# A change to a kernel

A Trainium2 kernel in raw Bass. Each change is traced through the code before it is run; then its result is given, and at the end why.

## The inputs

From the reference program:

~~~python
D_MODEL = 1024
BATCH = 1
SEQ = 1024
DEPTH = 1
BLOCK = 128
HEAD_DIM = 64
A_HEADS = 4
A_QK = 32
A_V = 2 * A_QK
B_QHEADS = 4
B_KVHEADS = 2
B_WINDOW = 128
C_PATTERNS = ((128, 1), (512, 4), (2048, 16))
C_HEADS = 4
D_HEADS = 4
D_TOPK_MAX = 256
IDX_HEADS = 8
IDX_DIM = 32
REL_BUCKETS = 32
REL_MAX_DIST = 2048
A_BIAS0 = 0
B_BIAS0 = A_BIAS0 + A_HEADS
C_BIAS0 = B_BIAS0 + B_QHEADS
D_BIAS0 = C_BIAS0 + len(C_PATTERNS) * C_HEADS
N_BIAS_HEADS = D_BIAS0 + D_HEADS
N_BRANCH = 4
BRANCH_WIDTH = 256
N_EXPERTS = 16
N_GROUPS = 4
EXPERTS_PER_GROUP = N_EXPERTS // N_GROUPS
TOP_K = 2
GROUP_SCORE_TOPK = 2
D_FF_EXPERT = 256
MOE_BLOCK = 128
DEEPNORM_ALPHA = (2 * DEPTH) ** 0.25
DEEPNORM_BETA = (8 * DEPTH) ** -0.25
IN_WIDTH = sum(w for _, w in IN_SPLITS)
kernel_name = 'hybrid_gated_four_mixer_deepnorm_moe'
_drawn_inputs = setup_inputs
def setup_inputs(seed: int = 0) -> dict:
    key = jax.random.key(seed)
    ks = jax.random.split(key, 21)
    L, D, E, F = DEPTH, D_MODEL, N_EXPERTS, D_FF_EXPERT
    def nrm(k, shape, s):
        return jax.random.normal(k, shape, jnp.float32) * s
    return {
        'x': nrm(ks[0], (BATCH, SEQ, D), 1.0),
        'c': nrm(ks[1], (BATCH, D), 1.0),
        'rel_table': nrm(ks[2], (REL_BUCKETS, N_BIAS_HEADS), 0.5),
        'w_router': nrm(ks[3], (D, E), D ** -0.5),
        'b_router': nrm(ks[4], (E,), 0.01),
        'w_ada': nrm(ks[5], (L, D, 6 * D), 0.1 * D ** -0.5),
        'b_ada': nrm(ks[6], (L, 6 * D), 0.01),
        'w_in': nrm(ks[7], (L, D, IN_WIDTH), D ** -0.5),
        'a_lambda_q': nrm(ks[8], (L, 2, A_QK), 0.1),
        'a_lambda_k': nrm(ks[9], (L, 2, A_QK), 0.1),
        'a_subln_g': 1.0 + nrm(ks[10], (L, A_V), 0.01),
        'b_sinks': nrm(ks[11], (L, B_QHEADS), 0.5),
        'w_branch': nrm(ks[12], (L, N_BRANCH, BRANCH_WIDTH, D), BRANCH_WIDTH ** -0.5),
        'w_out': nrm(ks[13], (L, D, D), DEEPNORM_BETA * D ** -0.5),
        'ln1_g': 1.0 + nrm(ks[14], (L, D), 0.01),
        'ln1_b': nrm(ks[15], (L, D), 0.01),
        'w_exp_gate': nrm(ks[16], (L, E, D, F), D ** -0.5),
        'w_exp_up': nrm(ks[17], (L, E, D, F), D ** -0.5),
        'w_exp_down': nrm(ks[18], (L, E, F, D), DEEPNORM_BETA * F ** -0.5),
        'ln2_g': 1.0 + nrm(ks[19], (L, D), 0.01),
        'ln2_b': nrm(ks[20], (L, D), 0.01),
    }
def setup_inputs(seed=0):
    import zlib
    import numpy as np
    out = dict(_drawn_inputs(seed))
    spreads = {}
    factors = {'a_subln_g': 7.229, 'b_sinks': 23.08, 'ln2_g': 32.247, 'ln2_b': 33.487}
    for name, (base, spread) in spreads.items():
        noise = np.random.default_rng([zlib.crc32(name.encode()), seed]).standard_normal(out[name].shape)
        drawn = base * np.exp(spread * noise) if base else spread * noise
        out[name] = __import__('jax').numpy.asarray(drawn.astype(out[name].dtype))
    for name, factor in factors.items():
        out[name] = (out[name] * factor).astype(out[name].dtype)
    return out
~~~

## The kernel

This version passes the check below. Parts that the changes do not touch are left out, as marked.

~~~python
import math
from contextlib import ExitStack
import numpy as np
import concourse.bass as bass
from concourse import mybir
F32 = mybir.dt.float32
ALU = mybir.AluOpType
ACT = mybir.ActivationFunctionType
AX = mybir.AxisListType
P = 128
D = 1024
S = 1024
KT = D // P
NT = S // P
HALF = 512
HD = 64
NE = 16
FF = 256
NB = 2 * S // P + NE - 1
ALPHA = 2.0 ** 0.25
EPS = 1e-5
LAM0 = 0.8 - 0.6 * math.exp(0.0)
TOPK = 256
MASKED = -1.0e30
TAKEN = -3.0e38
LOWEST = -3.4e38
SPLITS = (("a_q", 256), ("a_k", 256), ("a_v", 256), ("b_q", 256), ("b_k", 128), ("b_v", 128),
          ("c_q", 768), ("c_k", 768), ("c_v", 768), ("d_q", 256), ("d_k", 64), ("d_v", 64),
          ("i_q", 256), ("i_k", 32), ("i_w", 8), ("gate", 4096))
COL = {}
for _n, _w in SPLITS:
    COL[_n] = sum(w for _, w in SPLITS[:len(COL)])
IN_WIDTH = sum(w for _, w in SPLITS)
TABLES = (("A", 0, 1024, 1023, 1, 1023), ("B", 4, 256, 255, 1, 127), ("C0", 8, 256, 255, 1, 128),
          ("C1", 12, 256, 255, 4, 128), ("C2", 16, 128, 127, 8, 127), ("D", 20, 1024, 1023, 1, 1023))
TAB_OFF, _o = {}, 0
for _t in TABLES:
    TAB_OFF[_t[0]] = _o
    _o += _t[2] + P
TAB_W = _o
def table_constants():
    onehot = np.zeros((32, TAB_W), np.float32)
    mask = np.zeros((4, TAB_W), np.float32)
    for name, _, width, d0, dil, most in TABLES:
# ... lines 45 to 60 left out
    return dict(before=(p[:, None] < p[None, :]).astype(np.float32), ones=np.ones((P, P), np.float32),
                iota_row=np.broadcast_to(p, (P, P)).copy(),
                token_id=(p[:, None] + P * np.arange(NT, dtype=np.float32)[None, :]), onehot=onehot, tabmask=mask, headsel=sel.reshape(4, 256), blockones=blockones,
                ident=np.eye(P, dtype=np.float32), causal=tri, iota=iota)
N_TAB = sum(-(-(x[2] + P) // HALF) for x in TABLES)
def build(nc, t, out, scratch):
    ctx = ExitStack()
    with ctx:
        def sb(name, shape, dt=F32):
            return ctx.enter_context(nc.sbuf_tensor(name, shape, dt))
        def sem(name):
            return ctx.enter_context(nc.semaphore(name))
        KB = 256
        uT_ = sb("uT", [P, KT, S])
        oT_ = sb("oT", [P, 4, 2, S])
        ring_ = sb("ring", [P, 2, KT * HALF])
        qkv_ = sb("qkv", [P, 32 * KB])
        strips_ = sb("strips", [P, 30 * KB])
        SR = sb("SR", [P, 4, S])
        PT = sb("PT", [P, 2, S])
# ... lines 81 to 86 left out
        badaT = sb("badaT", [P, 48])
        modT = sb("modT", [P, 48])
        cT = sb("cT", [P, 2, KT])
        lamq = sb("lamq", [32, 2, 2])
# ... lines 91 to 112 left out
        ring = [ring_[:, i, :].rearrange("p (k n) -> p k n", k=KT) for i in range(2)]
        qT = qkv_[:, 0:2 * S].rearrange("p (a s) -> p a s", a=2)
        kT = qkv_[:, 2 * S:4 * S].rearrange("p (a s) -> p a s", a=2)
        V = qkv_[:, 4 * S:6 * S].rearrange("p (t n) -> p t n", t=NT)
# ... lines 117 to 129 left out
        pb = [ctx.enter_context(nc.psum_tensor(f"pb{i}", [P, HALF], F32)) for i in range(2)]
        psS = [ctx.enter_context(nc.psum_tensor(f"psS{i}", [P, S], F32)) for i in range(2)]
        psT = ctx.enter_context(nc.psum_tensor("psT", [P, S], F32))
        XG, XT, YB = (qkv_[:, 2 * i * S:2 * (i + 1) * S].rearrange("p (r s) -> p r s", r=2) for i in range(3))
        SIG, HN, HT = (qkv_[:, 6 * S + i * HALF:6 * S + (i + 1) * HALF].rearrange("p (r s) -> p r s", r=2) for i in range(3))
        before, ones, iota_row = (SR[:, 3, i * P:(i + 1) * P] for i in range(3))
# ... lines 136 to 139 left out
        small = strips_[:, 6 * S + 11 * P:6 * S + 12 * P]
        pair = [(psT[:, 0:HALF], psT[:, HALF:S]), (pb[0][:], pb[1][:])]
        const_in = sem("const_in")
        x_in = sem("x_in")
        piece_step, piece_summed = sem("piece_step"), sem("piece_summed")
        vecs_in, vecs_T, c_ready = sem("vecs_in"), sem("vecs_T"), sem("c_ready")
        w_landed = [sem("w_landed0"), sem("w_landed1")]
        ada_used = sem("ada_used")
        ada_summed = sem("ada_summed")
        w_used = sem("w_used")
        cond_ready = sem("cond_ready")
        lam_ops = sem("lam_ops")
        lam_sum = sem("lam_sum")
        lam_exp = sem("lam_exp")
        mod_sum = sem("mod_sum")
        mod_ready = sem("mod_ready")
        out_ready, out_taken = sem("out_ready"), sem("out_taken")
        tab_ready, tab_taken, tab_out = sem("tab_ready"), sem("tab_taken"), sem("tab_out")
        stripD_in = sem("stripD_in")
        ada_in = [sem("ada_in0"), sem("ada_in1")]
        shifted_out = sem("shifted_out")
        strip_in, stripAD_in = sem("strip_in"), sem("stripAD_in")
        scores_ready, scores_taken = sem("scores_ready"), sem("scores_taken")
# ... lines 163 to 200 left out
        silu_ready, pool_step, gather_go = sem("silu_ready"), sem("pool_step"), sem("gather_go")
        phase = sem("phase")
        dve_step, act_step = sem("dve_step"), sem("act_step")
        w = t["w_in"][0]
        def ada(c):
            return [(t["w_ada"][0], HALF * c, HALF, 0)]
        chunks = [ada(c) for c in range(4)]
        chunks.append([(w, COL["i_q"], 256, 0)] + [(w, COL["i_k"], 32, 256 + 32 * r) for r in range(4)]
                      + [(w, COL["i_w"], 8, 384)])
        PROJ = {}
        WITH_ADA = ("C0", "C1", "C2", "A")
        def branch_chunks(name, q, k, v):
            PROJ[name] = len(chunks)
            chunks.append([(w, q, 256, 0)] + k)
            chunks.append([v])
        bk, dk = COL["b_k"], COL["d_k"]
        branch_chunks("B", COL["b_q"], [(w, bk, 64, 256), (w, bk, 64, 320), (w, bk + 64, 64, 384),
# ... lines 218 to 223 left out
        ORDER = ("B", "C0", "C1", "C2", "A", "D")
        VCOLS = {"A": 256, "B": 128, "C0": 256, "C1": 256, "C2": 256, "D": 64}
        KCOLS = {"A": 2, "B": 2, "C0": 2, "C1": 2, "C2": 2, "D": 1}
        BASE = {"B": 0, "C0": 32, "C1": 64, "C2": 96, "A": 128, "D": 192}
        N_IDX = 8 * (NT - 2)
        def units(name):
            for j in range(NT):
                for h in range(4):
                    if name in "AD":
                        yield h, j, 0, j + 1
                    elif name == "C1":
                        yield h, j, j - j % 2, j + 1
                    elif name == "C2":
                        yield h, j, j, j + 1
                    else:
                        yield h, j, max(0, j - 1), j + 1
        def pt_banks(k0, k1):
            return -(-(k1 - k0) // 4)
# ... lines 242 to 247 left out
        def bias_strip(name, h, n):
            if name in "AD":
                return stripAD[:, h, S - n:S]
            if name == "B":
                return stripB[:, h, 256 - n:256]
            g = int(name[1])
            return stripC[g][:, h, 256 - n:256] if g < 2 else stripC[g][:, h, 0:P]
        def idx_tile(j):
            at = sum((i + 1) * P for i in range(2, j))
            return isel[:, at:at + (j + 1) * P]
        def tile_tokens(ap, name, j):
            if name == "C1":
                return ap.rearrange("p (a r) -> p r a", r=4)[:, j // 2, (j % 2) * P:(j % 2) * P + P]
            if name == "C2":
                return ap.rearrange("p (a r) -> p r a", r=8)[:, j, :]
            return ap[:, j * P:(j + 1) * P]
        def half_in_order(dst, src, name, hf):
            if name in ("C1", "C2"):
                r = 4 if name == "C1" else 8
                n = HALF // r
                return (dst.rearrange("p (r a) -> p r a", r=r)[:, :, hf * n:(hf + 1) * n],
                        src.rearrange("p (a r) -> p r a", r=r))
            return dst[:, hf * HALF:(hf + 1) * HALF], src
        def rows_to_tokens(dst, src, name, hf):
            if name in ("C1", "C2"):
                r = 4 if name == "C1" else 8
                return (dst.rearrange("p (a r) -> p r a", r=r)[:, hf * r // 2:(hf + 1) * r // 2, :],
                        src.rearrange("p (r a) -> p r a", r=r // 2))
            return dst[:, hf * HALF:(hf + 1) * HALF], src
        RAW = {"A": 0, "B": 1, "C0": 2, "C1": 0, "C2": 3, "D": 3}
        def stand(eng, n):
            eng.drain().then_inc(phase, 1)
            eng.wait_ge(phase, 5 * n)
# ... lines 281 to 283 left out
        picked = strips_[:, 6 * S + 7 * P:6 * S + 8 * P]
        earlier = PT[:, 1, 0:(NT + 1) * NE]
        topw, rank, blk, moved = (PT[:, 1, 2 * P + 2 * NT * i:2 * P + 2 * NT * (i + 1)] for i in range(4))
        blk_sum = PT[:, 1, 3 * P:3 * P + NB]
        blk_new = PT[:, 1, 3 * P + 32:3 * P + 32 + NB]
        blk_tmp = PT[:, 1, 3 * P + 64:3 * P + 64 + NB]
        blk_cmp = PT[:, 1, HALF:HALF + NB * NE].rearrange("p (b e) -> p b e", e=NE)
        ada_acc = oT_[:, 0, :, :].rearrange("p a s -> p (a s)")
        ada_w = [PT[:, i, :].rearrange("p (k n) -> p k n", n=P) for i in range(2)]
        onehot = SR[0:32, :, :].rearrange("p r s -> p (r s)")[:, 0:TAB_W]
        relt = PT[0:32, 0, 0:24]
        bcols = SR[:, 0:2, :].rearrange("p r (c n) -> p (r c n)", n=64)
        fac = [SR[0:4, g, :] for g in range(3)]
        fmax = SR[0:4, 3, :]
        fden = [PT[0:4, 0, :], PT[0:4, 1, :], bm[0:4, 0, :]]
        N_CONST = 12
        vecs = PT[0:56, 1, HALF:HALF + P]
        down_all = isel[:, 0:4 * S].rearrange("p (r n) -> p r n", r=2)
        def refill(b):
            return not isinstance(b, int) or b >= 2
        def blocks(eng, step_of):
            step_of(0, 0, 0)
            step_of(1, 1, 1)
            step_of(2, 0, 2)
            step_of(3, 1, 3)
            with eng.Fori(2, NB // 2) as i:
                step_of(i * 2, 0, 2)
                step_of(i * 2 + 1, 1, 3)
            step_of(NB - 1, 0, NB - 1)
        OUTS = {"A": 16 + 6 + NT + 32 + 5 * (8 + NT + 32)}
        ADA_AT = {name: 16 + 6 + NT + 8 * i + (i + 1) * (8 + NT + 32) for i, name in enumerate(WITH_ADA)}
        def strip(eng, dst, name, h, s):
            width = {x[0]: x[2] for x in TABLES}[name]
            c0 = TAB_OFF[name] + P - 1
            src = scratch["shifted"][h, 0:P * (TAB_W + P)].rearrange("(p n) -> p n", p=P)[:, c0:c0 + width]
            eng.dma_start(dst, src).then_inc(s, 16)
        block = ctx.enter_context(nc.Block())
        @block.sync
        def _(sp):
            def chunk(n):
                if 2 <= n < 6:
                    sp.wait_ge(ada_used, n - 1)
                elif n >= 6:
                    sp.wait_ge(w_used, n - 5)
                for src, c0, wd, at in chunks[n]:
                    sp.dma_start(ring[n % 2][:, :, at:at + wd],
                                 src[:, c0:c0 + wd].rearrange("(k p) n -> p k n", p=P)).then_inc(w_landed[n % 2], 16)
            chunk(0)
            chunk(1)
            for n in range(2, 5):
                chunk(n)
            sp.wait_ge(tab_taken, N_TAB)
            sp.dma_start(scratch["gtab"], isel[0:4, 0:TAB_W]).then_inc(tab_out, 16)
            sp.wait_ge(tab_out, 16)
            for h in range(4):
                sp.dma_start(scratch["shifted"][h, 0:P * (TAB_W + P + 1)].rearrange("(p n) -> p n", p=P)[:, 0:TAB_W],
                             scratch["gtab"][h:h + 1, :].broadcast_to([P, TAB_W])).then_inc(shifted_out, 16)
            chunk(5)
            sp.wait_ge(shifted_out, 64)
            for h in range(4):
                strip(sp, stripB[:, h, :], "B", h, strip_in)
                for g in range(3):
                    strip(sp, stripC[g][:, h, :], f"C{g}", h, strip_in)
                strip(sp, stripAD[:, h, :], "A", h, stripAD_in)
            for n in range(6, PROJ["C0"] + 2):
                chunk(n)
            for i, name in enumerate(WITH_ADA):
                for m in range(8):
                    sp.wait_ge(out_ready, ADA_AT[name] + max(0, 2 * m - 2))
                    if name == "A" and m == 0:
                        sp.wait_ge(norm_taken, 4 + 24)
                    c0 = 2 * D + (8 * i + m) * P
                    sp.dma_start(ada_w[m % 2], t["w_ada"][0][:, c0:c0 + P].rearrange("(k p) n -> p k n", p=P)
                                 ).then_inc(ada_in[m % 2], 16)
                for n in range(PROJ[name] + 2, PROJ[name] + 4):
                    chunk(n)
            stand(sp, 1)
            sp.wait_ge(gcols_out, 32)
            for r, src in enumerate((scratch["gates"][0:1, :], t["ln1_g"], t["ln1_b"],
                                     scratch["gates"][1:2, :], t["ln2_g"], t["ln2_b"])):
                sp.dma_start(rows[:, r, :], src.broadcast_to([P, D])).then_inc(rows_in, 16)
            for d in range(KT):
                if d >= 2:
# ... lines 367 to 417 left out
        def _(pe):
# ... lines 419 to 425 left out
            last_pt = {0: 0, 1: 0}
            def landed(n):
                pe.wait_ge(w_landed[n % 2], 16 * sum(len(chunks[i]) for i in range(n % 2, n + 1, 2)))
            def bank():
                if n_out >= 2:
                    pe.wait_ge(out_taken, n_out - 1)
                return pb[n_out % 2]
            def norm_bank():
                if n_norm >= 2:
                    pe.wait_ge(norm_taken, n_norm - 1)
                return psT[:, (n_norm % 2) * HALF:(n_norm % 2 + 1) * HALF]
            pe.wait_ge(vecs_in, 48)
            nc.tensor.transpose(psT[:, 0:56], vecs, ident[0:56, 0:56]).then_inc(vecs_T, 1)
            pe.wait_ge(const_in, 16 * N_CONST)
            n = 0
            for name, h0, width, *_ in TABLES:
                for c in range(0, width + P, HALF):
                    wd = min(HALF, width + P - c)
                    if n >= 2:
                        pe.wait_ge(tab_taken, n - 1)
                    at = TAB_OFF[name] + c
                    mm(psS[n % 2][0:4, 0:wd], PT[0:32, 0, h0:h0 + 4], onehot[:, at:at + wd],
                       start=True, stop=True).then_inc(tab_ready, 1)
                    n += 1
            pe.wait_ge(lam_ops, 1)
            mm(psT[:, HALF:HALF + 2], PT[0:32, 1, 0:P], PT[0:32, 1, P:P + 2], start=True, stop=True).then_inc(lam_sum, 1)
            for m in range(2 * KT):
                if m % 4 == 0:
                    pe.wait_ge(ada_summed, m // 4 + 1)
                last = mm(psT[:, m:m + 1], ada_acc[:, m * P:(m + 1) * P], ones_col[:], start=True, stop=True)
            last.then_inc(mod_sum, 1)
            pe.wait_ge(x_in, 16 * NT)
            for k in range(KT):
                for hf in range(2):
                    o = bank()
                    for q in range(4):
                        last = nc.tensor.transpose(o[:, q * P:(q + 1) * P], xn[:, 4 * hf + q, k * P:(k + 1) * P], ident[:])
                    last.then_inc(out_ready, 1)
                    n_out += 1
            pe.wait_ge(out_taken, n_out)
            def project_T(n, cols, with_ada=False):
                nonlocal n_out, n_ada
                for c in range(cols):
                    for hf in range(2):
                        o = bank()
                        for k in range(KT):
                            last = mm(o[:], ring[n % 2][:, k, c * P:(c + 1) * P], uT[:, k, hf * HALF:(hf + 1) * HALF],
                                      start=(k == 0), stop=(k == KT - 1))
                        last.then_inc(out_ready, 1)
                        n_out += 1
                        if with_ada:
                            i = n_ada % 2
                            pe.wait_ge(piece_summed, n_ada + 1)
                            mm(bank()[:, 0:1], ada_w[i][:, 0, :], ones_col[:], start=True, stop=True).then_inc(out_ready, 1)
                            n_out += 1
                            n_ada += 1
            def project_V(n, name, cols, at=0):
                nonlocal n_out
                for j in range(NT):
                    o = bank()
                    for k in range(KT):
                        last = mm(o[:, 0:cols], tile_tokens(uT[:, k, :], name, j), ring[n % 2][:, k, at:at + cols],
                                  start=(k == 0), stop=(k == KT - 1))
                    last.then_inc(out_ready, 1)
                    n_out += 1
            landed(4)
            project_T(4, 3)
            project_V(4, "I", 8, 384)
            pe.drain().then_inc(w_used, 1)
            pe.wait_ge(out_taken, n_out)
            for j in range(2, NT):
                for h in range(8):
                    if s >= 2:
                        pe.wait_ge(relu_taken, s - 1)
                    r = 32 * (h % 4)
                    for c in range(0, (j + 1) * P, HALF):
                        wd = min(HALF, (j + 1) * P - c)
                        last = mm(psS[s % 2][:, c:c + wd], qT[r:r + 32, h // 4, j * P:(j + 1) * P],
                                  ikT[r:r + 32, c:c + wd], start=True, stop=True)
                    last.then_inc(scores_ready, 1)
                    s += 1
            pe.wait_ge(relu_taken, s)
            for name in ORDER:
                n = PROJ[name]
                landed(n)
                project_T(n, 2 + KCOLS[name], name in WITH_ADA)
                pe.drain().then_inc(w_used, 1)
                landed(n + 1)
                project_V(n + 1, name, VCOLS[name])
                pe.drain().then_inc(w_used, 1)
                pe.wait_ge(out_taken, n_out)
                todo = list(units(name))
# ... lines 518 to 551 left out
                def weigh_values(i):
                    nonlocal n_out
                    h, j, k0, k1 = todo[i]
                    u = ORDER.index(name) * 32 + i
                    pe.wait_ge(pT_copied, BANKS[BASE[name] + (2 * i if name == "A" else i)])
                    o = bank()
                    vh = {"B": h // 2, "D": 0}.get(name, h)
                    for q in range(k0, k1):
                        last = mm(o[0:64, 0:P], V[:, q, vh * HD:(vh + 1) * HD],
                                  PT[:, u % 2, (q - k0) * P:(q - k0 + 1) * P], start=(q == k0), stop=(q == k1 - 1))
                    last.then_inc(out_ready, 1)
                    n_out += 1
# ... lines 564 to 582 left out
                if name == "C2":
# ... lines 584 to 593 left out
                    for g in range(3):
                        for pr in range(2):
                            for hf in range(2):
                                mm(norm_bank(), hsel[:, pr, :], fac[g][:, hf * HALF:(hf + 1) * HALF],
                                   start=True, stop=True).then_inc(norm_ready, 1)
                                n_norm += 1
                if name == "A":
                    for i in range(4):
                        pe.wait_ge(sq_ready, i + 1)
                        mm(norm_bank(), bones[:], bm[:, i % 2, 0:HALF], start=True, stop=True).then_inc(norm_ready, 1)
                        n_norm += 1
                if n_norm:
# ... lines 606 to 629 left out
            def to_vT(j):
                nonlocal n_out
                pe.wait_ge(x1_ready, j + 1)
                for hf in range(2):
                    o = bank()
                    for q in range(4):
                        k = 4 * hf + q
                        last = nc.tensor.transpose(o[:, q * P:(q + 1) * P], x1[:, j, k * P:(k + 1) * P], ident[:])
                    last.then_inc(out_ready, 1)
                    n_out += 1
# ... lines 640 to 662 left out
            mm(pb[0][:, 0:P], ones, earlier[:, 0:P], start=False, stop=True)
            mm(pb[0][:, P:P + NE], ones, earlier[:, P:P + NE], start=True, stop=True).then_inc(ranks, 1)
            pe.wait_ge(hots_ready, 1)
            for c in range(2 * NT):
# ... lines 667 to 670 left out
            def rows_T(b, r, least):
                pe.wait_ge(xg_in[r], (b // 2 + 1) * 16 if isinstance(b, int) else b * 8 + (16 - 8 * r))
                if refill(b + 1):
                    pe.wait_ge(xt_taken, b)
                for k in range(KT):
                    last = nc.tensor.transpose(psT[:, k * P:(k + 1) * P], XG[:, r, k * P:(k + 1) * P], ident[:])
                last.then_inc(xt_ready, 1)
            def pe_slot(b):
                return bass.ds(pe.value_load(block_slot[0:1, bass.ds(b, 1)], min_val=0, max_val=1), 1)
            def gate_up(b, r, slot):
                pe.wait_ge(e_in[r], (b // 2 + 1) * 48 if isinstance(b, int) else b * 24 + (48 - 24 * r))
                pe.wait_ge(xt_taken, b + 1)
                if refill(b):
                    pe.wait_ge(ht_taken, b - 1)
                for k in range(KT):
                    last = mm(pb[r][:], XT[:, r, k * P:(k + 1) * P], ring_[:, slot, k * HALF:(k + 1) * HALF],
                              start=(k == 0), stop=(k == KT - 1))
                last.then_inc(gu_ready, 1)
            def hidden_T(b, r):
                pe.wait_ge(h_ready, b + 1)
                for f in range(2):
                    last = nc.tensor.transpose(pb[r][:, f * P:(f + 1) * P], HN[:, r, f * P:(f + 1) * P], ident[:])
                last.then_inc(ht_ready, 1)
            def down(b, r, slot):
                pe.wait_ge(ht_taken, b + 1)
                if refill(b):
                    pe.wait_ge(yb_ready, b - 1)
                for c in range(2):
                    for f in range(2):
                        last = mm(psS[r][:, c * HALF:(c + 1) * HALF], HT[:, r, f * P:(f + 1) * P],
                                  down_all[:, slot, f * S + c * HALF:f * S + (c + 1) * HALF], start=(f == 0), stop=(f == 1))
                last.then_inc(down_ready, 1)
            def pe_block(b, r, least):
                slot = pe_slot(b)
                slot_before = pe_slot(b - 1) if least >= 1 else None
                if least < NB - 1:
                    rows_T(b + 1, 1 - r, least + 1)
                gate_up(b, r, slot)
                if least >= 1:
                    down(b - 1, 1 - r, slot_before)
                hidden_T(b, r)
# ... lines 712 to 715 left out
        def _(act):
            fn = nc.scalar.activation
            n_out = n_self = n_pt = n_vT = 0
            def take(dst, src, scale=1.0, bias=None):
                nonlocal n_out
                act.wait_ge(out_ready, n_out + 1)
                if bias is None:
                    ins = fn(dst, src, ACT.Copy, scale=scale)
                else:
                    ins = fn(dst, src, ACT.Identity, scale=scale, bias=bias)
                ins.then_inc(out_taken, 1)
                n_out += 1
            def nxt():
                return pb[n_out % 2]
# ... lines 730 to 732 left out
            for a, b in ((lamq[:, 0, :], t["a_lambda_q"][0].rearrange("m d -> d m")),
# ... lines 734 to 739 left out
                         (sink[:], t["b_sinks"][0:1, :].broadcast_to([P, 4]))):
                act.dma_start(a, b, allow_slow_non_contiguous=True).then_inc(const_in, 16)
            for j in range(NT):
                act.dma_start(xn[:, j, :], t["x"][0, j * P:(j + 1) * P, :]).then_inc(x_in, 16)
            act.wait_ge(c_ready, 1)
            fn(cT[:, 1, :], cT[:, 0, :], ACT.Exp, scale=-1.0).then_inc(act_step, 1)
            act.wait_ge(mod_ready, 1)
            for k in range(KT):
                for hf in range(2):
                    take(uT[:, k, hf * HALF:(hf + 1) * HALF], nxt()[:], scale=modT[:, 8 + k:9 + k], bias=modT[:, k:k + 1])
            act.wait_ge(lam_sum, 1)
            fn(lam[:, 0:2], psT[:, HALF:HALF + 2], ACT.Exp).then_inc(lam_exp, 1)
            for c in range(3):
                for hf in range(2):
# ... lines 754 to 758 left out
            for j in range(2, NT):
                for h in range(8):
                    act.wait_ge(scores_ready, s + 1)
                    if s >= 4:
                        act.wait_ge(relu_used, s - 3)
                    fn(SR[:, s % 4, 0:(j + 1) * P], psS[s % 2][:, 0:(j + 1) * P], ACT.Relu).then_inc(relu_taken, 1)
                    s += 1
            for name in ORDER:
# ... lines 767 to 777 left out
                def exps(i):
                    h, j, k0, k1 = todo[i]
                    n = (k1 - k0) * P
                    for m in range(2 if name == "A" else 1):
                        a = BASE[name] + (2 * i + m if name == "A" else i)
                        act.wait_ge(biased, a + 1)
                        fn(SR[:, a % 4, 0:n], SR[:, a % 4, 0:n], ACT.Exp, bias=negm[:, a:a + 1],
                           accum_out=den[:, a:a + 1]).then_inc(probs_ready, 1)
                def copy_probs(i):
# ... lines 787 to 793 left out
                    for b, c in enumerate(range(k0, k1, 4)):
                        wd = (min(c + 4, k1) - c) * P
                        act.wait_ge(pT_ready, n_pt + 1)
                        fn(PT[:, u % 2, b * HALF:b * HALF + wd], psT[:, b * HALF:b * HALF + wd], ACT.Copy).then_inc(pT_copied, 1)
                        n_pt += 1
                def take_output(i):
                    h, j, k0, k1 = todo[i]
                    dst = tile_tokens(oT[:, RAW[name], h // 2, :], name, j)
                    take(dst[(h % 2) * 64:(h % 2) * 64 + 64], nxt()[0:64, 0:P])
# ... lines 803 to 817 left out
                if name == "A":
                    for i in range(4):
                        act.wait_ge(ms_ready, i + 1)
                        fn(bm[:, i % 2, 0:HALF], bm[:, i % 2, 0:HALF], ACT.Sqrt, bias=epsc[:]).then_inc(rms_ready, 1)
            act.wait_ge(mod_ready, 2)
            for r, c0 in ((0, 16), (1, 40)):
                act.dma_start(scratch["gates"][r].rearrange("(k p) -> p k", p=P), modT[:, c0:c0 + 8],
                              allow_slow_non_contiguous=True).then_inc(gcols_out, 16)
            stand(act, 1)
            for n in range(4 * KT):
                act.wait_ge(gate_ready, n + 1)
                if n >= 4:
                    act.wait_ge(proj_taken, n - 3)
                fn(SR[:, n % 4, :], psS[n % 2][:], ACT.Sigmoid).then_inc(sig_ready, 1)
            stand(act, 2)
            def take_vT(j):
                nonlocal n_out
                for hf in range(2):
                    act.wait_ge(out_ready, n_out + 1)
                    for q in range(4):
                        k = 4 * hf + q
                        ins = fn(vT[:, k, j * P:(j + 1) * P], pb[n_out % 2][:, q * P:(q + 1) * P], ACT.Identity,
                                 scale=modT[:, 32 + k:33 + k], bias=modT[:, 24 + k:25 + k])
                    ins.then_inc(out_taken, 1)
                    n_out += 1
# ... lines 843 to 852 left out
            def take_rows(b, r, least):
                act.wait_ge(xt_ready, b + 1)
                if refill(b):
                    act.wait_ge(gu_ready, b - 1)
                for k in range(KT):
                    ins = fn(XT[:, r, k * P:(k + 1) * P], psT[:, k * P:(k + 1) * P], ACT.Identity,
                             scale=modT[:, 32 + k:33 + k], bias=modT[:, 24 + k:25 + k])
                ins.then_inc(xt_taken, 1)
            def store_results(b, r):
                act.wait_ge(yb_ready, b + 1)
                act.dma_start(scratch["yb"][bass.ds(b * P, P), :] if not isinstance(b, int) else
                              scratch["yb"][b * P:(b + 1) * P, :], YB[:, r, :]).then_inc(yb_out[r], 16)
# ... lines 865 to 884 left out
        def _(pool):
            pool.wait_ge(cond_ready, 1)
            for m in range(32):
                piece = ada_w[m % 2]
                pool.wait_ge(ada_in[m % 2], 16 * (m // 2 + 1))
                nc.gpsimd.tensor_tensor(piece, piece, cT[:, 1, :].unsqueeze(2).broadcast_to([P, KT, P]), ALU.mult
                                        ).then_inc(piece_step, 1)
                for i, n in enumerate((4, 2, 1)):
                    pool.wait_ge(piece_step, 3 * m + i + 1)
                    nc.gpsimd.tensor_tensor(piece[:, 0:n, :], piece[:, 0:n, :], piece[:, n:2 * n, :], ALU.add
                                            ).then_inc(piece_step if n > 1 else piece_summed, 1)
            pool.wait_ge(a_biased, 1)
            for h in range(4):
                strip(pool, stripAD[:, h, :], "D", h, stripD_in)
            pool.wait_ge(stripD_in, 64)
            n = 0
            for j in range(2, NT):
                pool.wait_ge(sel_ready, j - 1)
                for h in range(4):
                    if n >= 2:
                        pool.wait_ge(biased, BASE["D"] + 8 + n - 1)
                    elif n == 0:
                        pool.wait_ge(norm_taken, 4 + 24 + 4)
                        pool.wait_ge(sum_done, 2)
                    wd = (j + 1) * P
                    nc.gpsimd.tensor_tensor(bm[:, n % 2, 0:wd], stripAD[:, h, S - wd:S], idx_tile(j), ALU.add
                                            ).then_inc(bm_ready, 1)
                    n += 1
            stand(pool, 1)
            stand(pool, 2)
            stand(pool, 3)
            pool.wait_ge(x1_out, 16 * NT)
            pool.wait_ge(slots_ready, 1)
            def gather_rows(b, r, least):
                if refill(b):
                    pool.wait_ge(xt_ready, b - 1)
                idx = slot_idx[:, b:b + 1] if isinstance(b, int) else slot_idx[:, bass.ds(b, 1)]
                nc.gpsimd.tensor_copy(slot_now[:, r:r + 1], idx).then_inc(pool_step, 1)
                pool.wait_ge(pool_step, b + 1)
                pool.sem_inc(gather_go, 1)
                nc.gpsimd.indirect_dma_start(XG[:, r, :], None, scratch["x1"],
                                             bass.IndirectOffsetOnAxis(ap=slot_now[:, r:r + 1], axis=0)
                                             ).then_inc(xg_in[r], 16)
            blocks(pool, gather_rows)
            pool.wait_ge(yb_out[0], 16 * (NB // 2 + 1))
            pool.wait_ge(yb_out[1], 16 * (NB // 2))
            for c in range(2 * NT):
                j, m = c // 2, c % 2
                if c >= 4:
                    pool.wait_ge(y_added, c // 2 - 1)
                nc.gpsimd.indirect_dma_start(picks[:, c % 4, :], None, scratch["yb"],
                                             bass.IndirectOffsetOnAxis(ap=dest_idx[:, 8 * m + j:8 * m + j + 1], axis=0)
                                             ).then_inc(pick_in[c % 4], 16)
        @block.vector
        def _(dve):
            v = nc.vector
            n_self = 0
            def step(ins):
                nonlocal n_self
                n_self += 1
                ins.then_inc(dve_step, 1)
                dve.wait_ge(dve_step, n_self)
            v.memset(epsc[:], EPS)
            v.memset(ones_col[:], 1.0)
            dve.wait_ge(vecs_T, 1)
            v.tensor_copy(badaT[:], psT[:, 0:48])
            v.tensor_copy(cT[:, 0, :], psT[:, 48:56]).then_inc(c_ready, 1)
            dve.wait_ge(act_step, 1)
            step(v.tensor_scalar(cT[:, 1, :], cT[:, 1, :], 1.0, None, ALU.add))
            step(v.reciprocal(cT[:, 1, :], cT[:, 1, :]))
            v.tensor_tensor(cT[:, 1, :], cT[:, 1, :], cT[:, 0, :], ALU.mult).then_inc(cond_ready, 1)
            dve.wait_ge(cond_ready, 1)
            for n in range(4):
                acc = ada_acc[:, n * HALF:(n + 1) * HALF]
                dve.wait_ge(w_landed[n % 2], 16 * (n // 2 + 1))
                step(v.tensor_scalar(acc, ring[n % 2][:, 0, :], cT[:, 1, 0:1], None, ALU.mult))
                for k in range(1, KT):
                    step(v.scalar_tensor_tensor(acc, ring[n % 2][:, k, :], cT[:, 1, k:k + 1], acc, ALU.mult, ALU.add))
                dve.sem_inc(ada_used, 1)
                dve.sem_inc(ada_summed, 1)
            dve.wait_ge(const_in, 16 * N_CONST)
            v.memset(PT[0:32, 1, 0:P], 1.0)
            v.tensor_tensor(PT[0:32, 1, P:P + 2], lamq[:, 0, :], lamq[:, 1, :], ALU.mult).then_inc(lam_ops, 1)
            n = 0
            for name, h0, width, *_ in TABLES:
                for c in range(0, width + P, HALF):
                    wd = min(HALF, width + P - c)
                    at = TAB_OFF[name] + c
                    dve.wait_ge(tab_ready, n + 1)
                    v.tensor_tensor(isel[0:4, at:at + wd], psS[n % 2][0:4, 0:wd], isel[0:4, at:at + wd], ALU.add
                                    ).then_inc(tab_taken, 1)
                    n += 1
            dve.wait_ge(mod_sum, 1)
            step(v.tensor_tensor(modT[:, 0:16], psT[:, 0:16], badaT[:, 0:16], ALU.add))
            v.tensor_scalar(modT[:, 8:16], modT[:, 8:16], 1.0, None, ALU.add).then_inc(mod_ready, 1)
            dve.wait_ge(lam_exp, 1)
            step(v.tensor_tensor(lam[:, 2:3], lam[:, 1:2], lam[:, 0:1], ALU.subtract))
            step(v.tensor_scalar(lam[:, 3:4], lam[:, 2:3], -LAM0, None, ALU.add))
            step(v.tensor_scalar(subg[:], subg[:], 1.0 - LAM0, None, ALU.mult))
            dve.wait_ge(tab_out, 16)
            s = 0
            for j in range(2, NT):
                acc = idx_tile(j)
                wd = (j + 1) * P
                for h in range(8):
                    dve.wait_ge(relu_taken, s + 1)
                    if h == 0:
                        ins = v.tensor_scalar(acc, SR[:, s % 4, 0:wd], iw[:, j, 0:1], None, ALU.mult)
                    else:
                        ins = v.scalar_tensor_tensor(acc, SR[:, s % 4, 0:wd], iw[:, j, h:h + 1], acc, ALU.mult, ALU.add)
                    ins.then_inc(relu_used, 1)
                    s += 1
                    dve.wait_ge(relu_used, s)
                step(v.tensor_tensor(acc[:, j * P:], acc[:, j * P:], causal[:], ALU.add))
            def top_k(j, r0=0, r1=TOPK // 8):
                acc = idx_tile(j)
                for _ in range(r0, r1):
                    step(v.max(top8[:], acc))
                    step(v.match_replace(acc, top8[:], acc, TAKEN))
                if r1 == TOPK // 8:
                    v.tensor_scalar(acc, acc, TAKEN, MASKED, ALU.not_equal, ALU.mult).then_inc(sel_ready, 1)
            n_norm = n_diff = 0
            def norm_src():
                nonlocal n_norm
                dve.wait_ge(norm_ready, n_norm + 1)
                n_norm += 1
                return psT[:, ((n_norm - 1) % 2) * HALF:((n_norm - 1) % 2 + 1) * HALF]
            TOPS = {"B": ((2,), (3, 0, 16)), "C0": ((3, 16), (4,)), "C1": ((5,),), "C2": ((6,),), "A": ((7,),), "D": ()}
            for name in ORDER:
# ... lines 1014 to 1019 left out
                if name == "D":
                    step(v.tensor_tensor(modT[:, 16:48], modT[:, 16:48], badaT[:, 16:48], ALU.add))
                    for c0 in (16, 32):
                        step(v.tensor_scalar(modT[:, c0:c0 + 8], modT[:, c0:c0 + 8], 1.0, None, ALU.add))
                    v.tensor_scalar(modT[:, 40:48], modT[:, 40:48], 1.0, None, ALU.add).then_inc(mod_ready, 1)
                    dve.wait_ge(stripD_in, 64)
                for i, (h, j, k0, k1) in enumerate(units(name)):
                    wd = (k1 - k0) * P
                    maps = 2 if name == "A" else 1
                    for m in range(maps):
# ... lines 1030 to 1042 left out
                        dve.wait_ge(scores_taken, a + 1)
                        v.tensor_scalar(negm[:, a:a + 1], mx[:, a:a + 1], -1.0, None, ALU.mult).then_inc(biased, 1)
                    if name == "A":
                        if i == 31:
# ... lines 1047 to 1073 left out
                if name == "C2":
                    for g in range(3):
                        for st in (fac[g], fden[g]):
                            for hf in range(2):
                                dst, src = rows_to_tokens(st, norm_src()[0:4, :], f"C{g}", hf)
                                v.tensor_copy(dst, src).then_inc(norm_taken, 1)
                    dve.wait_ge(norm_taken, n_norm)
                    step(v.tensor_tensor(fmax, fac[0], fac[1], ALU.max))
# ... lines 1082 to 1133 left out
            def layer_norm(dst, tmp, r, n):
                for hf in range(2):
                    ins = v.bn_stats(stats[:, 0, hf, :], tmp[:, hf * HALF:(hf + 1) * HALF])
                    step(ins)
                step(v.bn_aggr(mv[:, 0, :], stats[:, 0, :, :].rearrange("p a b -> p (a b)")))
                dve.sem_inc(var_ready, 1)
                dve.wait_ge(sd_ready, n + 1)
                step(v.reciprocal(sd[:, 1:2], sd[:, 0:1]))
                step(v.tensor_scalar(dst, tmp, mv[:, 0, 0:1], sd[:, 1:2], ALU.subtract, ALU.mult))
                step(v.tensor_tensor(dst, dst, rows[:, r, :], ALU.mult))
                return v.tensor_tensor(dst, dst, rows[:, r + 1, :], ALU.add)
            dve.wait_ge(rows_in, 96)
            tmp = SR[:, 2, :]
            for j in range(NT):
                dve.wait_ge(y_ready, j + 1)
                v.tensor_tensor(tmp, psS[j % 2][:], rows[:, 0, :], ALU.mult).then_inc(y_taken, 1)
                dve.wait_ge(y_taken, j + 1)
                dve.wait_ge(xr_in[j % 2], 16 * (j // 2 + 1))
# ... lines 1152 to 1157 left out
            R = [route[:, i] for i in range(11)]
# ... lines 1159 to 1177 left out
            def first_best(mask, vals, n, tmp_):
                iot = iota[:, 0:n].unsqueeze(1).broadcast_to([P, NT, n])
                spread = c1.unsqueeze(2).broadcast_to([P, NT, n])
                step(v.tensor_reduce(c1, vals, AX.X, ALU.max))
                step(v.tensor_tensor(tmp_, vals, spread, ALU.is_equal))
                step(v.tensor_tensor(tmp_, tmp_, iot, ALU.mult))
                step(v.tensor_reduce(c1, tmp_, AX.X, ALU.min))
                step(v.tensor_tensor(mask, iot, spread, ALU.is_equal))
# ... lines 1186 to 1256 left out
            def results(b, r, least):
                dve.wait_ge(down_ready, b + 1)
                if refill(b):
                    dve.wait_ge(yb_out[r], b // 2 * 16 if isinstance(b, int) else b * 8 - 8 * r)
                v.tensor_copy(YB[:, r, :], psS[r][:]).then_inc(yb_ready, 1)
            def dve_block(b, r, least):
                dve.wait_ge(gsig_ready, b + 1)
                v.tensor_tensor(SIG[:, r, :], pb[r][:, 0:FF], SIG[:, r, :], ALU.mult).then_inc(silu_ready, 1)
                dve.wait_ge(silu_ready, b + 1)
                if refill(b):
                    dve.wait_ge(ht_ready, b - 1)
                v.tensor_tensor(HN[:, r, :], pb[r][:, FF:2 * FF], SIG[:, r, :], ALU.mult).then_inc(h_ready, 1)
                if least >= 1:
                    results(b - 1, 1 - r, least - 1)
# ... lines 1271 to 1285 left out
_INS = ['x', 'c', 'rel_table', 'w_router', 'b_router', 'w_ada', 'b_ada', 'w_in', 'a_lambda_q', 'a_lambda_k',
        'a_subln_g', 'b_sinks', 'w_branch', 'w_out', 'ln1_g', 'ln1_b', 'w_exp_gate', 'w_exp_up', 'w_exp_down',
        'ln2_g', 'ln2_b']
def kernel(**inputs):
# ... lines 1290 to 1294 left out
    t = {name: nc.dram_tensor(f"in_{name}", a.shape, mybir.dt.from_np(a.dtype), kind="ExternalInput").ap()
         for name, a in arrays.items()}
    out = nc.dram_tensor("out", (1, S, D), F32, kind="ExternalOutput").ap()
    scratch = {"gtab": nc.dram_tensor("gtab", (4, TAB_W), F32, kind="Internal").ap(),
               "shifted": nc.dram_tensor("shifted", (4, P * (TAB_W + P + 1)), F32, kind="Internal").ap(),
               "x1": nc.dram_tensor("x1_rows", (S, D), F32, kind="Internal").ap(),
               "yb": nc.dram_tensor("block_results", (NB * P, D), F32, kind="Internal").ap(),
               "gates": nc.dram_tensor("gate_rows", (2, D), F32, kind="Internal").ap()}
# ... lines 1303 to 1306 left out
~~~

## The check

Each version is built for the chip and then run in the instruction-level simulator with its race detector on. The run must end, and the outputs must be finite and agree with the reference within bounds. A version can fail by a data race, a semaphore race, a deadlock, NaN or inf, wrong values, a read of memory that it has not written, or a refusal by the build. The simulator fills memory that was never written with NaN and refuses most reads of bytes that still belong to an earlier tile.

## Change 1, to the kernel above

~~~diff
--- before.py
+++ after.py
@@ -1,5 +1,6 @@
 import math
 from contextlib import ExitStack
+from itertools import islice
 import numpy as np
 import concourse.bass as bass
 from concourse import mybir
@@ -144,6 +145,7 @@
         piece_step, piece_summed = sem("piece_step"), sem("piece_summed")
         vecs_in, vecs_T, c_ready = sem("vecs_in"), sem("vecs_T"), sem("c_ready")
         w_landed = [sem("w_landed0"), sem("w_landed1")]
+        ada_uT_in = [sem("ada_uT_in0"), sem("ada_uT_in1")]
         ada_used = sem("ada_used")
         ada_summed = sem("ada_summed")
         w_used = sem("w_used")
@@ -204,7 +206,7 @@
         w = t["w_in"][0]
         def ada(c):
             return [(t["w_ada"][0], HALF * c, HALF, 0)]
-        chunks = [ada(c) for c in range(4)]
+        chunks = [ada(0), ada(1)]
         chunks.append([(w, COL["i_q"], 256, 0)] + [(w, COL["i_k"], 32, 256 + 32 * r) for r in range(4)]
                       + [(w, COL["i_w"], 8, 384)])
         PROJ = {}
@@ -288,6 +290,7 @@
         blk_new = PT[:, 1, 3 * P + 32:3 * P + 32 + NB]
         blk_tmp = PT[:, 1, 3 * P + 64:3 * P + 64 + NB]
         blk_cmp = PT[:, 1, HALF:HALF + NB * NE].rearrange("p (b e) -> p b e", e=NE)
+        ada_uT = [uT_[:, 4 * i:4 * i + 4, :].rearrange("p a (b n) -> p (a b) n", n=HALF) for i in range(2)]
         ada_acc = oT_[:, 0, :, :].rearrange("p a s -> p (a s)")
         ada_w = [PT[:, i, :].rearrange("p (k n) -> p k n", n=P) for i in range(2)]
         onehot = SR[0:32, :, :].rearrange("p r s -> p (r s)")[:, 0:TAB_W]
@@ -321,31 +324,33 @@
         @block.sync
         def _(sp):
             def chunk(n):
-                if 2 <= n < 6:
+                if 2 <= n < 4:
                     sp.wait_ge(ada_used, n - 1)
-                elif n >= 6:
-                    sp.wait_ge(w_used, n - 5)
+                elif n >= 4:
+                    sp.wait_ge(w_used, n - 3)
                 for src, c0, wd, at in chunks[n]:
                     sp.dma_start(ring[n % 2][:, :, at:at + wd],
                                  src[:, c0:c0 + wd].rearrange("(k p) n -> p k n", p=P)).then_inc(w_landed[n % 2], 16)
             chunk(0)
             chunk(1)
-            for n in range(2, 5):
-                chunk(n)
+            for i in range(2):
+                sp.dma_start(ada_uT[i], ada(2 + i)[0][0][:, (2 + i) * HALF:(3 + i) * HALF]
+                             .rearrange("(k p) n -> p k n", p=P)).then_inc(ada_uT_in[i], 16)
+            chunk(2)
+            chunk(3)
             sp.wait_ge(tab_taken, N_TAB)
             sp.dma_start(scratch["gtab"], isel[0:4, 0:TAB_W]).then_inc(tab_out, 16)
             sp.wait_ge(tab_out, 16)
             for h in range(4):
                 sp.dma_start(scratch["shifted"][h, 0:P * (TAB_W + P + 1)].rearrange("(p n) -> p n", p=P)[:, 0:TAB_W],
                              scratch["gtab"][h:h + 1, :].broadcast_to([P, TAB_W])).then_inc(shifted_out, 16)
-            chunk(5)
             sp.wait_ge(shifted_out, 64)
             for h in range(4):
                 strip(sp, stripB[:, h, :], "B", h, strip_in)
                 for g in range(3):
                     strip(sp, stripC[g][:, h, :], f"C{g}", h, strip_in)
                 strip(sp, stripAD[:, h, :], "A", h, stripAD_in)
-            for n in range(6, PROJ["C0"] + 2):
+            for n in range(4, PROJ["C0"] + 2):
                 chunk(n)
             for i, name in enumerate(WITH_ADA):
                 for m in range(8):
@@ -436,17 +441,6 @@
                 return psT[:, (n_norm % 2) * HALF:(n_norm % 2 + 1) * HALF]
             pe.wait_ge(vecs_in, 48)
             nc.tensor.transpose(psT[:, 0:56], vecs, ident[0:56, 0:56]).then_inc(vecs_T, 1)
-            pe.wait_ge(const_in, 16 * N_CONST)
-            n = 0
-            for name, h0, width, *_ in TABLES:
-                for c in range(0, width + P, HALF):
-                    wd = min(HALF, width + P - c)
-                    if n >= 2:
-                        pe.wait_ge(tab_taken, n - 1)
-                    at = TAB_OFF[name] + c
-                    mm(psS[n % 2][0:4, 0:wd], PT[0:32, 0, h0:h0 + 4], onehot[:, at:at + wd],
-                       start=True, stop=True).then_inc(tab_ready, 1)
-                    n += 1
             pe.wait_ge(lam_ops, 1)
             mm(psT[:, HALF:HALF + 2], PT[0:32, 1, 0:P], PT[0:32, 1, P:P + 2], start=True, stop=True).then_inc(lam_sum, 1)
             for m in range(2 * KT):
@@ -463,7 +457,7 @@
                     last.then_inc(out_ready, 1)
                     n_out += 1
             pe.wait_ge(out_taken, n_out)
-            def project_T(n, cols, with_ada=False):
+            def project_T(n, cols, with_ada=False, between=()):
                 nonlocal n_out, n_ada
                 for c in range(cols):
                     for hf in range(2):
@@ -473,6 +467,8 @@
                                       start=(k == 0), stop=(k == KT - 1))
                         last.then_inc(out_ready, 1)
                         n_out += 1
+                        for _ in islice(between, 2):
+                            pass
                         if with_ada:
                             i = n_ada % 2
                             pe.wait_ge(piece_summed, n_ada + 1)
@@ -488,9 +484,25 @@
                                   start=(k == 0), stop=(k == KT - 1))
                     last.then_inc(out_ready, 1)
                     n_out += 1
-            landed(4)
-            project_T(4, 3)
-            project_V(4, "I", 8, 384)
+            def tables():
+                n = 0
+                for name, h0, width, *_ in TABLES:
+                    for c in range(0, width + P, HALF):
+                        wd = min(HALF, width + P - c)
+                        if n >= 2:
+                            pe.wait_ge(tab_taken, n - 1)
+                        at = TAB_OFF[name] + c
+                        mm(psS[n % 2][0:4, 0:wd], PT[0:32, 0, h0:h0 + 4], onehot[:, at:at + wd],
+                           start=True, stop=True).then_inc(tab_ready, 1)
+                        n += 1
+                        yield
+            landed(2)
+            pe.wait_ge(const_in, 16 * N_CONST)
+            tab = tables()
+            project_T(2, 3, between=tab)
+            for _ in tab:
+                pass
+            project_V(2, "I", 8, 384)
             pe.drain().then_inc(w_used, 1)
             pe.wait_ge(out_taken, n_out)
             for j in range(2, NT):
@@ -953,18 +965,22 @@
             step(v.tensor_scalar(cT[:, 1, :], cT[:, 1, :], 1.0, None, ALU.add))
             step(v.reciprocal(cT[:, 1, :], cT[:, 1, :]))
             v.tensor_tensor(cT[:, 1, :], cT[:, 1, :], cT[:, 0, :], ALU.mult).then_inc(cond_ready, 1)
+            dve.wait_ge(const_in, 16 * N_CONST)
+            v.memset(PT[0:32, 1, 0:P], 1.0)
+            v.tensor_tensor(PT[0:32, 1, P:P + 2], lamq[:, 0, :], lamq[:, 1, :], ALU.mult).then_inc(lam_ops, 1)
             dve.wait_ge(cond_ready, 1)
             for n in range(4):
                 acc = ada_acc[:, n * HALF:(n + 1) * HALF]
-                dve.wait_ge(w_landed[n % 2], 16 * (n // 2 + 1))
-                step(v.tensor_scalar(acc, ring[n % 2][:, 0, :], cT[:, 1, 0:1], None, ALU.mult))
+                src = ring[n] if n < 2 else ada_uT[n - 2]
+                dve.wait_ge(w_landed[n] if n < 2 else ada_uT_in[n - 2], 16)
+                step(v.tensor_scalar(acc, src[:, 0, :], cT[:, 1, 0:1], None, ALU.mult))
                 for k in range(1, KT):
-                    step(v.scalar_tensor_tensor(acc, ring[n % 2][:, k, :], cT[:, 1, k:k + 1], acc, ALU.mult, ALU.add))
+                    step(v.scalar_tensor_tensor(acc, src[:, k, :], cT[:, 1, k:k + 1], acc, ALU.mult, ALU.add))
                 dve.sem_inc(ada_used, 1)
                 dve.sem_inc(ada_summed, 1)
-            dve.wait_ge(const_in, 16 * N_CONST)
-            v.memset(PT[0:32, 1, 0:P], 1.0)
-            v.tensor_tensor(PT[0:32, 1, P:P + 2], lamq[:, 0, :], lamq[:, 1, :], ALU.mult).then_inc(lam_ops, 1)
+            dve.wait_ge(mod_sum, 1)
+            step(v.tensor_tensor(modT[:, 0:16], psT[:, 0:16], badaT[:, 0:16], ALU.add))
+            v.tensor_scalar(modT[:, 8:16], modT[:, 8:16], 1.0, None, ALU.add).then_inc(mod_ready, 1)
             n = 0
             for name, h0, width, *_ in TABLES:
                 for c in range(0, width + P, HALF):
@@ -974,9 +990,6 @@
                     v.tensor_tensor(isel[0:4, at:at + wd], psS[n % 2][0:4, 0:wd], isel[0:4, at:at + wd], ALU.add
                                     ).then_inc(tab_taken, 1)
                     n += 1
-            dve.wait_ge(mod_sum, 1)
-            step(v.tensor_tensor(modT[:, 0:16], psT[:, 0:16], badaT[:, 0:16], ALU.add))
-            v.tensor_scalar(modT[:, 8:16], modT[:, 8:16], 1.0, None, ALU.add).then_inc(mod_ready, 1)
             dve.wait_ge(lam_exp, 1)
             step(v.tensor_tensor(lam[:, 2:3], lam[:, 1:2], lam[:, 0:1], ALU.subtract))
             step(v.tensor_scalar(lam[:, 3:4], lam[:, 2:3], -LAM0, None, ALU.add))
~~~

### Trace

1. Hunks in order.
 - Import of `islice`.
 - New semaphores `ada_uT_in0/1`.
 - `chunks` begins with two ada pieces instead of four, so every later chunk index falls by 2.
 - New views `ada_uT[0..1]` of `uT_`.
 - sync queue: `chunk(n)` thresholds, two DMAs into `ada_uT`, `chunk(2)` and `chunk(3)` early, `chunk(5)` gone, later range starts at 4.
 - PE: the table matmuls (`psS[n % 2]`, `onehot` in `SR`, relt in `PT`) and the `const_in` wait leave the front; `project_T` gains `between`; a generator `tables()` runs inside the index projection; `landed(2)`.
 - DVE: the lambda operands move before the ada loop; the ada loop reads `ring` or `ada_uT`; the `modT[:, 0:16]` work and `mod_ready` move before the table additions.

2. Chunk numbering. Chunk 0 and 1 are ada, 2 is the index chunk, 3 and 4 are B. All later indices keep their parity because the shift is 2. `chunk(2)` waits `ada_used >= 1` and refills ring 0 after DVE read it; `chunk(3)` waits for 2. `chunk(4)` waits `w_used >= 1`, raised after chunk 2 is consumed. `chunk(5)` waits `w_used >= 2`, raised after B's first chunk. In general chunk n needs chunk n-2 used, which is count n-3, matching `sp.wait_ge(w_used, n - 3)`. `range(4, PROJ["C0"] + 2)` with `PROJ["C0"]` = 5 covers 4, 5, 6, and the loop over `WITH_ADA` goes on from 7. No chunk is lost.

3. Can a `w_landed` wait be met by the wrong DMAs? DVE waits for 16 on each ring. Only chunk 0 or 1 can have incremented by then, since chunk 2 and 3 wait on `ada_used`. `landed(2)` is 16 * (1 + 6) = 112, and chunk 4 is not issued until `w_used` 1, which PE raises after that wait. `landed(3)` excludes chunk 5 by the same chain. Each `ada_uT_in` has one DMA and one wait of 16.

4. The staging bytes. `uT_[:, 4*i:4*i+4, :]` is 4 * 1024 floats, and the view gives [P, 8, 512], the shape of the DMA source. The two halves are disjoint. Who writes `uT` next? ACT's `take(uT[:, k, ...])`, after `act.wait_ge(mod_ready, 1)`. DVE raises that after `mod_sum`, which PE raises after `ada_summed` 4, which DVE raises after each `step` has waited on `dve_step`. So the staged reads are complete before ACT overwrites them.

5. Lambda operands. `PT[0:32, 1, 0:130]` is written after `const_in` and is disjoint from `vecs` at columns 512 to 639. PE's lambda matmul waits `lam_ops`. The result goes to `psT` bank 1; the mod columns go to bank 0, and DVE's copies out of bank 0 precede `ada_summed` in DVE's order. The `const_in` DMAs are issued on ACT before `act.wait_ge(c_ready, 1)` in the printed lines, and `c_ready` needs nothing from them. PE's first transposes use `ident`, after `vecs_in`; the removed `const_in` wait reappears before the generator is used.

6. Is there a cycle? PE's `project_T` waits for ACT takes; ACT needs `mod_ready` 1 and `lam_sum`, both now produced before the tables. DVE waits `tab_ready`, produced by PE between groups; PE waits `tab_taken` from DVE, which is in its table loop by then. `lam_exp` comes from ACT after the 16 `uT` takes. No printed wait closes a loop.

7. Generator counts. Table pieces are ceil(1152/512) = 3, then 1, 1, 1, 1 and 3, so N_TAB = 10. The six projection groups each pull two: groups 1 to 5 take n = 0..9, the sixth takes none, and `for _ in tab` finds it exhausted. The default `()` yields nothing in the other calls. sync's `tab_taken >= 10` can be met.

8. `SR` and `PT` under the later tables. ACT's first `Relu` into `SR[:, 0, ...]` follows `scores_ready` 1, from a matmul that PE issues after the tables; the Trainium skill's tensor engine page states that matmuls start and complete in program order. The `ada_w` loads into `PT` wait on much later `out_ready` counts. Both close.

9. Which PSUM waits went with the moved block? In the tables, piece n waits `tab_taken >= n - 1`. The last, n = 9, waits for 8, so DVE has finished pieces 0..7 only. Piece 8 (table D, c = 512, width 512) is in `psS[0][0:4, 0:512]`; piece 9 (width 128) is in `psS[1][0:4, 0:128]`. DVE reads them in `v.tensor_tensor(isel[0:4, at:at + wd], psS[n % 2][0:4, 0:wd], ...)`. The next writer of `psS` is the index score loop: j = 2, s = 0 writes `psS[0][:, 0:384]`, s = 1 writes `psS[1][:, 0:384]`. Its guard is `if s >= 2: pe.wait_ge(relu_taken, s - 1)`, so s = 0 and s = 1 have none.

10. Does something else order DVE's pieces 8 and 9 before those writes? PE's waits between are `out_taken` in `bank()` and `pe.wait_ge(out_taken, n_out)`; the drain on `w_used` concerns PE itself. `out_taken` is raised by ACT takes, and the printed `take` waits only on `out_ready`, from PE. ACT's last printed wait on DVE before these takes is `mod_ready` 1.
 - Before the change `mod_ready` was raised after the whole table loop, so DVE tables, `mod_ready`, ACT takes, `out_taken` and PE scores formed a chain.
 - Now DVE raises `mod_ready` before `n = 0; for name, h0, width...`, so the chain carries nothing about the tables.
 - sync waits `tab_taken >= N_TAB`, but `landed(2)` needs only chunk 2, issued before that wait, so PE learns nothing through it.
 - ACT's `relu_used` wait starts at s = 4, too late.

 ACT lines 754 to 758 are left out; they sit among the index takes, and the printed lines give them no DVE dependence.

11. Is the pair a real conflict? Piece 8 reads partitions 0 to 3, columns 0 to 511 of `psS[0]`, and the s = 0 matmul writes partitions 0 to 127, columns 0 to 383 of the same bank. The bytes overlap. The Trainium skill's PSUM page says that TensorE writing a bank and quadrant while VectorE reads it is a collision, and asks for a semaphore guard. In time, a projection group and eight small `project_V` groups lie between, so the values would probably be right, but no semaphore orders the two accesses. Piece 9 and s = 1 meet in the same way in `psS[1]`.

12. Weighing. Numbering, staging, counts and liveness close. One fault remains: the score matmuls s = 0 and 1 over DVE's last two table reads, left unordered when `mod_ready` moved ahead of the tables. It is a missing edge on every schedule, so a race detector should name it in `psS`. The remaining doubt is the hidden ACT lines. Forecast: a data race.

Verdict before the run: it fails with a data race (chance of passing: 12 in 100).

### Result

The version failed with a data race.

~~~text
PsumBankConflict: PSUM bank conflict (core 0): PE WRITE(psS0) and the earlier DVE READ(psS0) both use PSUM bank 2, partitions 0-31, and nothing orders them: the earlier instruction is DVE instruction #52 and engine PE is only synchronized with DVE instructions through #51.
Prior Instruction I-9341 : DVE TensorTensor wait:S[tab_ready]>=9 out=[dt.float32@isel_set+3072:[[4224, 4], [1, 512]]] in=[dt.float32@psS0_set:[[1024, 4], [1, 512]], dt.float32@isel_set+3072:[[4224, 4], [1, 512]]] op=AluOpType.add  update:S[tab_taken]++1
Current Instruction I-1008 :  PE Matmult wait:S[out_taken]>=30 out=[dt.float32@psS0_set:[[1024, 128], [1, 384]]] in=[dt.float32@qkv_set+4096:[[8192, 32], [1, 384]], dt.float32@qkv_set+256:[[8192, 32], [1, 128]]] start_tensor_calc=True stop_tensor_calc=True tile_size=(32, 128) tile_position=(0, 0)  update:S[scores_ready]++1
~~~

## Trying a fix

Step 10 found this missing edge. DVE instruction #52, waiting `tab_ready` 9, is piece 8; PE, ordered only through #51, overwrites `psS0` after `out_taken` 30. PE must wait for all ten `tab_taken` increments before scoring, which also covers piece 9 and `psS[1]`.

~~~diff
--- before.py
+++ after.py
@@ -506,4 +506,5 @@
             pe.drain().then_inc(w_used, 1)
             pe.wait_ge(out_taken, n_out)
+            pe.wait_ge(tab_taken, N_TAB)
             for j in range(2, NT):
                 for h in range(8):
~~~

`tab_taken` reaches 10 only when every table addition has finished its PSUM read, so score matmuls s = 0 and 1 are both ordered. All ten table matmuls stand before the wait in PE's order, and DVE's table loop needs nothing from the scores, so no cycle arises. The staging change stays whole. The remaining risk is a later fault, hidden by this early stop, in the left-out lines. Chance of passing: 88 in 100.

The patched version passed the check.

The pass bears out the missing edge and shows no further fault in the simulator; the patched version was not run on a chip. The patch cures the fault: PE now holds both scores until the table reads are complete. It keeps every part of the change and gives up only the freedom to start s = 0 before piece 9 is read. The share of the wait that covers piece 9 was not tested alone.

## Why change 1 failed

In a two-slot rotation a wait one round behind leaves the last two reads unproven, and the next writer of the slots has to be ordered after them, by a wait of its own or through a chain of other waits. Before the change `mod_ready` came after the table loop and carried that order through ACT's takes to PE. On a chip the hazard is real in principle, by the skill's PSUM page; a projection group and eight `project_V` groups lie between, but no wait makes that work outlast the two reads.

The trace in hindsight. Steps 9 and 10 decided it, and both hold: the two unguarded score matmuls, and the chain that no longer covers the tables. Recounted: table pieces 3+1+1+1+1+3 = 10, the sixth projection group pulls none, `landed(2)` is 16 * 7 = 112, and the scores at j = 2 are 384 wide. The result settles step 10's doubt over the left-out ACT lines: they supplied no order for piece 8. The patched version bears out the numbering, staging and liveness closings of steps 2 to 7, for the simulator only. Piece 9 against s = 1, in step 11, is by the printed lines the same fault, though no message named it.

To carry over. When work that raises a semaphore is moved ahead of a loop, list what later waits on it also proved about that loop, and check the last two buffers of a two-slot rotation against their next writer.
